# A change to a kernel

A Trainium2 kernel in raw Bass. Each change is traced through the code before it is run; then its result is given, and at the end why.

## The inputs

From the reference program:

~~~python
D_MODEL = 1024
BATCH = 1
SEQ = 512
DEPTH = 1
CHUNK = 64
N_META = 16
META_PAD = (CHUNK - N_META % CHUNK) % CHUNK
RMS_EPS = 1e-6
GLA_HEADS = 4
GLA_DK = D_MODEL // 8
GLA_DV = D_MODEL // 4
GLA_GATE_RANK = 16
GLA_GATE_NORM = 16.0
GLA_QK = GLA_HEADS * GLA_DK
GLA_VW = GLA_HEADS * GLA_DV
SSD_D_INNER = 2 * D_MODEL
SSD_HEADDIM = 64
SSD_HEADS = SSD_D_INNER // SSD_HEADDIM
SSD_GROUPS = 4
SSD_HPG = SSD_HEADS // SSD_GROUPS
SSD_STATE = 128
SSD_CONV = 4
SSD_BC = SSD_GROUPS * SSD_STATE
SSD_XBC = SSD_D_INNER + 2 * SSD_BC
PEER_HEADS = 8
PEER_N_KEYS = 128
PEER_N_EXPERTS = PEER_N_KEYS * PEER_N_KEYS
PEER_KEY_DIM = 256
PEER_HALF = PEER_KEY_DIM // 2
PEER_TOPK = 16
PEER_BLOCK = 256
IN_SPLITS = (GLA_QK, GLA_QK, GLA_VW, GLA_VW, GLA_GATE_RANK, SSD_D_INNER, SSD_XBC, SSD_HEADS, D_MODEL, D_MODEL)
IN_WIDTH = GLA_QK * 2 + GLA_VW * 2 + GLA_GATE_RANK + SSD_D_INNER + SSD_XBC + SSD_HEADS + 2 * D_MODEL
MIX_W = D_MODEL
HEAD_DIM = 64
ATTN_W = MIX_W // 2
def setup_inputs(seed=0):
    out = dict(first_inputs(seed))
    for name, value in second_inputs(seed + 1).items():
        if name != "x":
            out[name + "_2"] = value
    return out
def setup_inputs(seed=0):
    import zlib
    import numpy as np
    out = dict(_drawn_inputs(seed))
    spreads = {}
    factors = {'attn_sinks_2': 5.375,
     'mix_post_norm_2': 3.501,
     'ffn_pre_norm_2': 3.547,
     'conv_b_2': 6.953,
     'ffn_post_norm_2': 4.627}
    for name, (base, spread) in spreads.items():
        noise = np.random.default_rng([zlib.crc32(name.encode()), seed]).standard_normal(out[name].shape)
        drawn = base * np.exp(spread * noise) if base else spread * noise
        out[name] = __import__('jax').numpy.asarray(drawn.astype(out[name].dtype))
    for name, factor in factors.items():
        out[name] = (out[name] * factor).astype(out[name].dtype)
    return out
~~~

## The kernel

This version passes the check below. Parts that the changes do not touch are left out, as marked.

~~~python
from contextlib import ExitStack
import numpy as np
import concourse.bass as bass
from concourse import mybir
F32 = mybir.dt.float32
F32R = mybir.dt.float32r
U32 = mybir.dt.uint32
ALU = mybir.AluOpType
ACT = mybir.ActivationFunctionType
AX = mybir.AxisListType.X
P = 128
D = 1024
KD = D // P
SEQ = 512
META = 16
L = META + SEQ
NB = SEQ // P
# ... lines 18 to 25 left out
A_HEADS, A_HD, KV_HEADS = 8, 64, 2
R_HEADS = 4
# ... lines 28 to 38 left out
CONST_AT, CONST2_AT = places(CONST_W), places(CONST2_W)
# ... lines 40 to 58 left out
    rot = np.zeros((P, P))
# ... lines 60 to 77 left out
        self.banks = ctx.enter_context(nc.psum_tensor("banks", [P, 8, 512], F32))
        self.consts = ctx.enter_context(nc.sbuf_tensor("consts", [P, CONST_N], F32))
        self.consts2 = None
# ... lines 81 to 87 left out
            def _(sp):
                for s in self.in_use:
                    sp.sem_clear(s)
# ... lines 91 to 93 left out
    def const(self, name):
        if name in CONST2_AT:
            a, b = CONST2_AT[name]
            return self.consts2[:, a:b]
        a, b = CONST_AT[name]
        return self.consts[:, a:b]
# ... lines 100 to 103 left out
        def _(sp):
            for to, source in pairs:
                sp.dma_start(to, source).then_inc(loaded, 16)
            sp.wait_ge(loaded, 16 * len(pairs))
# ... lines 108 to 111 left out
        def _(sp):
            sp.dma_start(to, source).then_inc(stored, 16)
            sp.wait_ge(stored, 16)
def norm_phase(k, name, src, dst, weight, groups, tiles, n, add=None):
# ... lines 116 to 118 left out
    squared, square_used, summed, root, recip, scaled = k.sems(name, "squared square_used summed root recip scaled")
    with ExitStack() as ctx:
        sq = ctx.enter_context(nc.sbuf_tensor(f"{name}_sq", [P, 2, n], F32))
        std = ctx.enter_context(nc.sbuf_tensor(f"{name}_std", [P, 2, n], F32))
        rstd = ctx.enter_context(nc.sbuf_tensor(f"{name}_rstd", [P, 2, n], F32))
        eps = ctx.enter_context(nc.sbuf_tensor(f"{name}_eps", [P, 1], F32))
        ones = k.const("ones")
        inv = 1.0 / (tiles * P)
# ... lines 127 to 179 left out
    nc.tensor.matmul(to, w[0], x[0], start=start, stop=False)
    nc.tensor.matmul(to, w[0], x[1], start=False, stop=False)
    return nc.tensor.matmul(to, w[1], x[0], start=False, stop=stop)
# ... lines 183 to 188 left out
        def _(act):
            for t in range(tiles):
                nc.scalar.activation(high[:, t, :], src[:, t, :], ACT.Copy).then_inc(high_done, 1)
        @block.vector
        def _(dve):
            for t in range(tiles):
                dve.wait_ge(high_done, t + 1)
                nc.vector.tensor_tensor(low[:, t, :], src[:, t, :], high[:, t, :].bitcast(F32), ALU.subtract).then_inc(low_done, 1)
# ... lines 197 to 212 left out
        def sb(nm, shape, dt=F32):
            return ctx.enter_context(nc.sbuf_tensor(f"{name}_{nm}", shape, dt))
# ... lines 215 to 233 left out
            def _(pool):
                split_source(pool, nc.gpsimd.tensor_tensor, range(1, kt, 3), x_low_pool)
            @block.sync
            def _(sp):
                with sp.Fori(0, mt // U) as g:
                    for r in range(U):
                        sp.wait_ge(low_done, g * U + (r + 1))
                        sp.dma_start(raw[:, r % raws, :],
                                     w_dram[bass.ds(g * U + r, 1), :, at:at + kt * P].rearrange("a p n -> (a p) n")
                                     ).then_inc(w_in[r % raws], 16)
# ... lines 244 to 248 left out
                        nc.tensor.transpose(turn[:, c * P:(c + 1) * P], source[:, c, 0:P], k.const("ident"))
# ... lines 250 to 291 left out
                def turn(g, first):
                    for r in range(U):
                        split(dve, g, r)
                        if r:
                            finish_tile(dve, g, r - 1)
                        elif not first:
                            finish_tile(dve, g - 1, U - 1)
# ... lines 299 to 361 left out
    SC = GLA_DK ** -0.5
# ... lines 363 to 368 left out
        def sb(n, shape):
            return ctx.enter_context(nc.sbuf_tensor(f"{name}_{n}", shape, F32))
# ... lines 371 to 379 left out
        att, attm = sb("att", [P, NB, P]), sb("attm", [META, META])
        S = sb("S", [P, 8, GLA_DV])
        B = k.banks
        ident, tri = k.const("ident"), k.const("tri16")
# ... lines 384 to 393 left out
            def _(sp):
                with sp.Fori(0, GLA_HEADS) as h:
                    sp.wait_ge(v_done, h + 1)
                    for to, source, arrived in ((raw[:, 0, :], wq, q_in), (raw[:, 1, :], wk, k_in),
                                                (raw[:, 2:4, :].rearrange("p c n -> p (c n)"), wv, v_in)):
                        sp.dma_start(to, source[bass.ds(h, 1)].rearrange("a p n -> (a p) n")).then_inc(arrived, 16)
            @block.gpsimd
            def _(pool):
                with pool.Fori(0, GLA_HEADS) as h:
                    pool.wait_ge(gate_done, h + 1)
                    nc.gpsimd.tensor_copy(gate_h[:], gate_w[:, bass.ds(h * P, P)]).then_inc(head_gate, 1)
# ... lines 405 to 552 left out
    B = k.banks
# ... lines 554 to 558 left out
        def sb(nm):
            return ctx.enter_context(nc.sbuf_tensor(f"{name}_{nm}", [P, n], F32))
# ... lines 561 to 619 left out
                nc.tensor.matmul(B[0:META, 1, m], k.const("ones")[0:META, 0:META], a[0:META, m], start=True, stop=True)
                for half in range(2):
                    nc.tensor.matmul(B[:, 2 + half, 0:nx], k.const(f"half{half}"), a[:, 0:nx], start=True, stop=True)
                nc.tensor.matmul(B[:, 4, 0:SSD_HEADS], k.const("ones")[0:META, :], a[0:META, m], start=True, stop=True
                                 ).then_inc(sums, 1)
def ssd_phase(k, name, hn, w_xbc, conv, skip, dt, acum, e_acum, to_end, e_total, e_total_m, y, spare):
    nc = k.nc
    B = k.banks
# ... lines 628 to 632 left out
     diff, absd, seg, m_ready, kv_done, decayed, state, inter_scaled, y_done, y_tok, y_turned, y_out, passed, passed_pool) = k.sems(
# ... lines 634 to 636 left out
        def sb(n, shape):
            return ctx.enter_context(nc.sbuf_tensor(f"{name}_{n}", shape, F32))
# ... lines 639 to 646 left out
        S, decay = sb("S", [P, 4, H * HD]), sb("decay", [P, H * HD])
        yt = sb("yt", [P, 2, H * HD])
        ident = k.const("ident")
# ... lines 650 to 923 left out
    B = k.banks
# ... lines 925 to 933 left out
        def sb(nm, shape, dt=F32):
            return ctx.enter_context(nc.sbuf_tensor(f"{name}_{nm}", shape, dt))
        raw = sb("raw", [P, RING, KD * P])
        high, low = sb("high", [P, 2, KD * P], F32R), sb("low", [P, 2, KD * P], F32R)
        eps, std, by_token, r_all = sb("eps", [P, 1]), sb("std", [P, NB]), sb("by_token", [P, NB]), sb("r_all", [P, SEQ])
        with nc.Block() as block:
            @block.sync
            def _(sp):
                for m in range(TILES):
                    if m >= RING:
                        sp.wait_ge(low_done, m - RING + 1)
                    sp.dma_start(raw[:, m % RING, :], w_q[m]).then_inc(w_in[m % RING], 16)
# ... lines 946 to 960 left out
                            last = nc.tensor.matmul(B[:, BUF, b:b + 1], total[:, b * P:(b + 1) * P], k.const("ones")[:, 0:1],
                                                    start=True, stop=True)
# ... lines 963 to 971 left out
                    last = nc.tensor.transpose(turned[:, c * P:(c + 1) * P], normed[:, c, 0:P], k.const("ident"))
# ... lines 973 to 1049 left out
        def _(sp):
            for to, source in pairs:
                sp.dma_start(to, source).then_inc(begun, 16)
# ... lines 1053 to 1063 left out
    B = k.banks
# ... lines 1065 to 1083 left out
        def sb(n, shape, dt=F32):
            return ctx.enter_context(nc.sbuf_tensor(f"{name}_{n}", shape, dt))
# ... lines 1086 to 1091 left out
        picked, total = sb("picked", [P, 3, H * TOPK]), sb("total", [P, H])
# ... lines 1093 to 1169 left out
                        last = nc.tensor.transpose(B[:, 4, j * P:(j + 1) * P], picked[:, j, :], k.const("ident"))
# ... lines 1171 to 1191 left out
                        nc.tensor.matmul(iota, k.const("ident"), k.const("iota"), start=True, stop=True)
                        nc.tensor.matmul(iota16, k.const("ident"), k.const("iota16"), start=True, stop=True).then_inc(tables, 1)
# ... lines 1194 to 1219 left out
                    last = nc.tensor.transpose(B[:, c, 0:P], sparse[:, c * P:(c + 1) * P], k.const("ident"))
# ... lines 1221 to 1232 left out
                def copy_out(n):
                    act.wait_ge(spread_done, n + 1)
                    half = n // GROUPS
                    if n % GROUPS == 0 and half:
                        act.wait_ge(w_stored, 16 * STORES * half)
                    i = (n % GROUPS) * PER
                    nc.scalar.activation(out[:, :, i:i + PER], B[:, 2 + n % 2, :].rearrange("p (t n) -> p n t", t=PER), ACT.Copy
                                         ).then_inc(copied, 1)
# ... lines 1241 to 1476 left out
def ssd_out_phase(k, name, w_z, w_up, w_gb, x, y, pair, norm_weight, mixed):
    nc = k.nc
    B = k.banks
# ... lines 1480 to 1494 left out
    with ExitStack() as ctx:
        def sb(nm, shape, dt=F32):
            return ctx.enter_context(nc.sbuf_tensor(f"{name}_{nm}", shape, dt))
        raw = sb("raw", [P, RING, KD * P])
        high, low = sb("high", [P, 2, KD * P], F32R), sb("low", [P, 2, KD * P], F32R)
        silu, sq, std = sb("silu", [P, 2, SEQ]), sb("sq", [P, 4, SEQ]), sb("std", [P, SEQ])
        eps = sb("eps", [P, 1])
        with nc.Block() as block:
            @block.sync
            def _(sp):
                for m in range(END):
                    if m >= RING:
                        sp.wait_ge(low_done, m - RING + 1)
                    sp.dma_start(raw[:, m % RING, :], sources[m]).then_inc(w_in[m % RING], 16)
# ... lines 1509 to 1529 left out
                        nc.tensor.matmul(B[:, BUF + g % 2, :], k.const("ones"), sq[:, 0, :], start=True, stop=True
                                         ).then_inc(square_sum, 1)
# ... lines 1532 to 1579 left out
            def _(dve):
# ... lines 1581 to 1584 left out
                def gate(m):
# ... lines 1586 to 1598 left out
                def scale(t):
                    dve.wait_ge(recip, t // 4 + 1)
                    dve.wait_ge(gated, t + 1)
                    nc.vector.scalar_tensor_tensor(y[:, t, :], y[:, t, :], norm_weight[:, t:t + 1], std[:], ALU.mult, ALU.mult
                                                   ).then_inc(scaled, 1)
# ... lines 1604 to 1630 left out
def gla_out_phase(k, name, w_gout, w_up, w_ga, w_out, x, o, pair, norm_weight, mixed, h):
    nc = k.nc
    B = k.banks
# ... lines 1634 to 1642 left out
    with ExitStack() as ctx:
        def sb(nm, shape, dt=F32):
            return ctx.enter_context(nc.sbuf_tensor(f"{name}_{nm}", shape, dt))
        raw = sb("raw", [P, RING, KD * P])
        high, low = sb("high", [P, 2, KD * P], F32R), sb("low", [P, 2, KD * P], F32R)
        gates, sq, std = sb("gates", [P, 2, SEQ]), sb("sq", [P, KD, SEQ]), sb("std", [P, GLA_HEADS, SEQ])
        eps = sb("eps", [P, 1])
        with nc.Block() as block:
            @block.sync
            def _(sp):
                for m in range(END):
                    if m >= RING:
                        sp.wait_ge(low_done, m - RING + 1)
                    sp.dma_start(raw[:, m % RING, :], sources[m]).then_inc(w_in[m % RING], 16)
# ... lines 1657 to 1675 left out
                            nc.tensor.matmul(B[:, BUF + g, :], k.const("ones"), sq[:, 2 * g, :], start=True, stop=True
                                             ).then_inc(square_sum, 1)
# ... lines 1678 to 1733 left out
            def _(dve):
# ... lines 1735 to 1738 left out
                def gate(m):
# ... lines 1740 to 1745 left out
                def scale(t):
                    dve.wait_ge(recip, t // 2 + 1)
                    dve.wait_ge(gated, min(t + 1, KD))
                    nc.vector.scalar_tensor_tensor(o[:, t, :], o[:, t, :], norm_weight[:, t:t + 1], std[:, t // 2, :], ALU.mult,
                                                   ALU.mult).then_inc(scaled, 1)
# ... lines 1751 to 1754 left out
                def mix(c):
                    dve.wait_ge(psum_read, GA + c + 1)
                    nc.vector.tensor_tensor(gates[:, c % 2, :], gates[:, c % 2, :], o[:, c, :], ALU.mult).then_inc(gate_out, 1)
                    dve.wait_ge(gate_out, c + 1)
                    nc.vector.tensor_tensor(mixed[:, c, :], mixed[:, c, :], gates[:, c % 2, :], ALU.add).then_inc(mixed_sum, 1)
# ... lines 1760 to 1792 left out
def mixer_in_phase(k, name, h, first_norm, second_norm, w_qkg, w_kv, pair, raw, qkg, key, value, loads):
    nc = k.nc
    B = k.banks
    QKG, KEY, VA = 2 * KD, 2 * KD, 2 * KD + 1
    BUF, SLOTS = 5, 4
# ... lines 1798 to 1801 left out
     square_sum, root, recip, spread, spread_out, evicted, scaled, silu_done, values_out, loaded) = k.sems(
# ... lines 1803 to 1807 left out
    with ExitStack() as ctx:
        def sb(nm, shape, dt=F32):
            return ctx.enter_context(nc.sbuf_tensor(f"{name}_{nm}", shape, dt))
        high, low = sb("high", [P, 4, KD, P], F32R), sb("low", [P, 4, KD, P], F32R)
        sq, total = sb("sq", [P, SLOTS, SEQ]), sb("total", [P, 2, SEQ])
        eps, gain, both, square_gain = sb("eps", [P, 2]), sb("gain", [P, KD]), sb("both", [P, KD]), sb("square_gain", [P, KD])
        r_both = sb("r_both", [P, SEQ])
        std, by_token = sb("std", [P, 2, NB]), sb("by_token", [P, 2, NB])
        with nc.Block() as block:
# ... lines 1817 to 1881 left out
            def _(act):
# ... lines 1883 to 1894 left out
                def root_of(i):
                    act.wait_ge(square_sum, i + 1)
                    nc.scalar.activation(std[:, i, :], B[:, 5, i * NB:(i + 1) * NB], ACT.Sqrt, bias=eps[:, 1 - i:2 - i],
                                         scale=1.0 / D).then_inc(root, 1)
# ... lines 1899 to 1929 left out
                for j, banks in ((0, (3, 4)), (1, (0, 1))):
                    act.wait_ge(product, VA + 2 + j)
                    for b in range(NB):
                        at = P + 2 * P * j
                        nc.scalar.activation(value[:, b, at:at + 2 * P], B[:, banks[b // 2], (b % 2) * 2 * P:(b % 2 + 1) * 2 * P],
                                             ACT.Copy, scale=by_token[:, 0, b:b + 1]).then_inc(values_out, 1)
            @block.vector
            def _(dve):
# ... lines 1938 to 1945 left out
                def add_square(i, c):
                    dve.wait_ge((squared, plain_squared)[i], c + 1)
# ... lines 1948 to 1951 left out
                def invert(i):
                    dve.wait_ge(root, i + 1)
                    nc.vector.reciprocal(by_token[:, i, :], std[:, i, :]).then_inc(recip, 1)
# ... lines 1955 to 1962 left out
                def scale(c):
                    if c == 0:
                        dve.wait_ge(spread, 2)
                    nc.vector.scalar_tensor_tensor(h[:, c, :], h[:, c, :], first_norm[:, c:c + 1], B[:, 7, :], ALU.mult, ALU.mult
                                                   ).then_inc(scaled, 1)
                nc.vector.memset(eps[:, 0:1], EPS).then_inc(eps_set, 1)
                nc.vector.memset(eps[:, 1:2], EPS * EPS).then_inc(eps_set, 1)
# ... lines 1970 to 1986 left out
                for m in range(4, QKG + 5):
# ... lines 1988 to 1990 left out
                        for c in (2 * (m - 4), 2 * (m - 4) + 1):
                            if c:
                                add_square(1, c)
                    if m == 11:
                        invert(1)
                    evict(m - 4)
                    if m >= 13:
                        scale(m - 13)
                weight_low(QKG + 5)
def token_mixers_phase(k, name, q, key, value, sinks, out, rq, rkey, gate, rout):
    nc = k.nc
    B = k.banks
    SC, R_SC = A_HD ** -0.5, P ** -0.5
    (q_tile, scored, masked, max_done, exp_done, inv, normed, turned, turned_out, o_done, o_out, sunk) = k.sems(
        name, "q_tile scored masked max_done exp_done inv normed turned turned_out o_done o_out sunk")
    (rotated, cosd, sind, pair, outer, inner_done, att_ready, kz_turned, kz_copied, kv_done, state, v_head, ro_done, ro_out,
     mean_done, centred, squared, var_done, root, r_inv, r_normed, final) = k.sems(
        name, "rotated cosd sind pair outer inner_done att_ready kz_turned kz_copied kv_done state v_head ro_done ro_out "
              "mean_done centred squared var_done root r_inv r_normed final")
    UNITS = [(kv, b) for b in range(NB) for kv in range(KV_HEADS)]
    N = len(UNITS)
    assert R_HEADS == A_HEADS // KV_HEADS
# ... lines 2013 to 2024 stand in the diff
        cos, sin, ones = k.const("cos"), k.const("sin"), k.const("ones")
        blocks = "p (b n) -> p b n"
        def width(b):
            return 2 * P if b else P
        def head(a, h):
            return a[:, bass.ds(h, 1), :].rearrange("p a n -> p (a n)")
        def table(name, h):
            a, _ = CONST2_AT[name]
            return k.consts2[:, bass.ds(h * P + a, P)].unsqueeze(1).to_broadcast([P, NB, P])
# ... lines 2034 to 2225 stand in the diff
    BUF, SLOTS = 4, 4
    FIRST_WEIGHTS = {2: 0, 4: 1}
    (eps_set, x_high, x_low, high_done, low_done, product, copied, squared, added, square_sum, root, recip, spread) = k.sems(
        name, "eps_set x_high x_low high_done low_done product copied squared added square_sum root recip spread")
    w_in = k.sems(name, " ".join(f"w_in{r}" for r in range(RING)))
    with ExitStack() as ctx:
        def sb(nm, shape, dt=F32):
            return ctx.enter_context(nc.sbuf_tensor(f"{name}_{nm}", shape, dt))
        raw = sb("raw", [P, RING, KD * P])
        high, low = sb("high", [P, 2, KD * P], F32R), sb("low", [P, 2, KD * P], F32R)
        sq, total = sb("sq", [P, SLOTS, SEQ]), sb("total", [P, SEQ])
        eps, std, by_token = sb("eps", [P, 1]), sb("std", [P, NB]), sb("by_token", [P, NB])
        with nc.Block() as block:
            @block.sync
            def _(sp):
                for m in range(KD):
                    if m >= RING:
                        sp.wait_ge(low_done, m - RING + 1)
                    sp.dma_start(raw[:, m % RING, :], w_out[m]).then_inc(w_in[m % RING], 16)
            @block.tensor
            def _(pe):
                for m in range(KD):
                    pe.wait_ge(low_done, m + 1)
                    if m >= BUF:
                        pe.wait_ge(squared, m - BUF + 1)
                    for c in range(KD):
                        if m == 0:
                            pe.wait_ge(x_low, c + 1)
                        last = product3(nc, B[:, m % BUF, :], [a[:, m % 2, c * P:(c + 1) * P] for a in (high, low)],
                                        [a[:, c, :] for a in pair], c == 0, c == KD - 1)
                    last.then_inc(product, 1)
                pe.wait_ge(added, KD - 1)
                for b in range(NB):
                    last = nc.tensor.matmul(B[:, BUF, b:b + 1], total[:, b * P:(b + 1) * P], k.const("ones")[:, 0:1],
# ... lines 2260 to 2262 left out
                for b in range(NB):
                    last = nc.tensor.matmul(spread_bank[:, b * P:(b + 1) * P], by_token[:, b:b + 1].to_broadcast([P, P]),
                                            k.const("ident"), start=True, stop=True)
                last.then_inc(spread, 1)
            @block.scalar
            def _(act):
# ... lines 2269 to 2273 left out
                def evict(m):
# ... lines 2275 to 2277 left out
                    nc.scalar.activation(x3[:, m, :], B[:, m % BUF, :], ACT.Copy, scale=post_norm[:, m:m + 1]).then_inc(copied, 1)
                    nc.scalar.activation(total[:] if m == 0 else sq[:, m % SLOTS, :], B[:, m % BUF, :], ACT.Square
                                         ).then_inc(squared, 1)
                for c in range(KD):
                    nc.scalar.activation(pair[0][:, c, :], mix[:, c, :], ACT.Copy).then_inc(x_high, 1)
# ... lines 2283 to 2290 left out
                nc.scalar.activation(std[:], B[:, BUF, 0:NB], ACT.Sqrt, bias=eps[:, 0:1], scale=1.0 / D).then_inc(root, 1)
            @block.vector
            def _(dve):
# ... lines 2294 to 2297 left out
                nc.vector.memset(eps[:], EPS).then_inc(eps_set, 1)
# ... lines 2299 to 2314 left out
def feed_forward_phase(k, name, x2, x3, post_bank, pre_norm, out_norm, pair, w_up, taps, y, w_down, out):
    nc = k.nc
    B = k.banks
    UP, CHUNKS = 2 * FT, 3
    WEIGHTS = UP + CHUNKS * KD
    BUF, SLOTS, LAG = 5, 4, 4
# ... lines 2321 to 2333 left out
    def width(m):
        return KD * P if m < UP or (m - UP) % CHUNKS < 2 else FT * P - 2 * KD * P
    sources = [w_up[m] for m in range(UP)] + [w_down[m, :, j * KD * P:j * KD * P + width(UP + j)]
                                              for m in range(KD) for j in range(CHUNKS)]
    with ExitStack() as ctx:
        def sb(nm, shape, dt=F32):
            return ctx.enter_context(nc.sbuf_tensor(f"{name}_{nm}", shape, dt))
# ... lines 2341 to 2343 left out
        eps, std, by_token = sb("eps", [P, 1]), sb("std", [P, 2, NB]), sb("by_token", [P, 2, NB])
        total = ge[:, 0, :]
# ... lines 2346 to 2366 left out
                        last = nc.tensor.matmul(bank[:, b:b + 1], total[:, b * P:(b + 1) * P], k.const("ones")[:, 0:1],
                                                start=True, stop=True)
# ... lines 2369 to 2541 left out
            def _(pool):
                pool.wait_ge(assembled, KD)
                for c in POOL_ADDS:
                    pool.wait_ge(out_scaled, c + 1)
                    nc.gpsimd.tensor_tensor(x2[:, c, :], x2[:, c, :], x3[:, c, :], ALU.add).then_inc(out_ready_pool, 1)
def tiled(w, width=P):
# ... lines 2548 to 2591 left out
    both = np.concatenate([np.concatenate([np.arange(f * P, f * P + P), D_FF + np.arange(f * P, f * P + P)]) for f in range(FT)])
# ... lines 2593 to 2598 left out
def pair_of(nc, ctx, name, tiles, n):
    return [ctx.enter_context(nc.sbuf_tensor(f"{name}_{part}", [P, tiles, n], F32R)) for part in ("high", "low")]
def first_mixer(k, d, h, ln_ffn, ln_final, mix_pre):
    nc = k.nc
    with ExitStack() as ctx:
        def sb(n, shape):
            return ctx.enter_context(nc.sbuf_tensor(n, shape, F32))
# ... lines 2606 to 2609 left out
        with ExitStack() as scan:
            def sb2(n, shape):
                return scan.enter_context(nc.sbuf_tensor(n, shape, F32))
# ... lines 2613 to 2640 left out
        pair = pair_of(nc, ctx, "mixer", KD, SEQ)
        gla_out_phase(k, "gla_out", d["w_gout"], d["w_up_gla"], d["w_ga"], d["w_out"], x, o_x, pair, gla_norm, mixed_x,
                      h[:, :, META:L])
def first_experts(k, d, hx, ln_ffn):
    nc = k.nc
    with ExitStack() as ctx:
        def sb(n, shape):
            return ctx.enter_context(nc.sbuf_tensor(n, shape, F32))
# ... lines 2649 to 2654 left out
        normed = shared[:, n0:n0 + KD * SEQ].rearrange("p (c n) -> p c n", n=SEQ)
        sq = shared[:, n0 + KD * SEQ:n0 + (KD + 4) * SEQ].rearrange("p (c n) -> p c n", n=SEQ)
# ... lines 2657 to 2670 left out
def second_block(k, d, x2, ln_final, mix_pre, out):
    nc = k.nc
    with ExitStack() as ctx:
        def sb(n, shape):
            return ctx.enter_context(nc.sbuf_tensor(n, shape, F32))
# ... lines 2676 to 2678 left out
        with ExitStack() as inner:
# ... lines 2680 to 2682 left out
            pair = pair_of(nc, inner, "mixer2", KD, SEQ)
            mix = sb2("mix2", [P, KD, SEQ])
            qkg = sb2("qkg", [P, 16, SEQ])
            key, value = sb2("key", [P, SEQ]), sb2("value", [P, NB, 5 * P])
# ... lines 2687 to 2694 left out
        pair = pair_of(nc, ctx, "ffn", KD, SEQ)
# ... lines 2696 to 2719 left out
~~~

## The check

Each version is built for the chip and then run in the instruction-level simulator with its race detector on. The run must end, and the outputs must be finite and agree with the reference within bounds. A version can fail by a data race, a semaphore race, a deadlock, NaN or inf, wrong values, a read of memory that it has not written, or a refusal by the build. The simulator fills memory that was never written with NaN and refuses most reads of bytes that still belong to an earlier tile. The race detector takes semaphore waits and drains, with what follows from them, as order. Queue order serves between TensorE's matmuls and transposes, except in the row-tile case below; on another engine it does not order a compute instruction's write after an earlier compute instruction's read, whatever the distance. It also counts as data races, when nothing orders them, two engines on one PSUM bank and 32-partition quadrant, reads included; two matmuls from different row tiles of one tiling mode into one bank and quadrant; and two Pool instructions in which different Q7 cores both read or both write the same 16 partitions, the cores being counted from each operand's start partition. A wait on an engine's compute instruction covers its earlier compute instructions. Most reads of SBUF or PSUM bytes last written under another tensor's name are refused, padding included.

## Change 1, to the kernel above

~~~diff
--- before.py
+++ after.py
@@ -2013,12 +2013,11 @@
     with ExitStack() as ctx:
         def sb(n, shape):
             return ctx.enter_context(nc.sbuf_tensor(f"{name}_{n}", shape, F32))
-        qt = sb("qt", [P, SEQ])
         sc, pr, pt = sb("sc", [P, 2, 1 + 2 * P]), sb("pr", [P, 2, 1 + 2 * P]), sb("pt", [P, 2, 2 * P])
         nmax, total, rinv = sb("nmax", [P, N]), sb("total", [P, N]), sb("rinv", [P, N])
         tc, ts = sb("tc", [P, 2, SEQ]), sb("ts", [P, 2, SEQ])
         qp, kp, qx, kz = (sb(n, [P, SEQ]) for n in ("qp", "kp", "qx", "kz"))
-        att, kzt, vh = sb("att", [P, SEQ]), sb("kzt", [P, SEQ]), sb("vh", [P, NB, P])
+        att, kzt = sb("att", [P, SEQ]), sb("kzt", [P, SEQ])
         S = sb("S", [P, NB, P])
         o, cent, sq, std, eps = sb("o", [P, SEQ]), sb("cent", [P, SEQ]), sb("sq", [P, SEQ]), sb("std", [P, SEQ]), sb("eps", [P, 1])
         band, ident = k.const("band"), k.const("ident")
@@ -2034,192 +2033,192 @@
         def block(b):
             return slice(b * P, (b + 1) * P)
         with nc.Block() as program:
-            @program.gpsimd
-            def _(pool):
-                with pool.Fori(0, R_HEADS) as t:
-                    pool.wait_ge(scored, t * N + 1)
-                    nc.gpsimd.tensor_copy(qt[:], head(q, t)).then_inc(q_tile, 1)
-                    pool.wait_ge(final, t + 1)
-                    nc.gpsimd.tensor_copy(vh[:], value[:, :, bass.ds(t * P + P, P)]).then_inc(v_head, 1)
             @program.tensor
             def _(pe):
-                pe.sem_inc(scored, 1)
-                with pe.Fori(0, R_HEADS) as t:
-                    def scores(u):
-                        kv, b = UNITS[u]
-                        r = slice(kv * A_HD, kv * A_HD + A_HD)
-                        pe.wait_ge(masked, t * N + u + 1)
-                        nc.tensor.matmul(B[:, u % 2, 0:width(b)], qt[r, block(b)],
-                                         key[r, max(b - 1, 0) * P:(b + 1) * P], start=True, stop=True).then_inc(scored, 1)
-                    def turn(u):
-                        kv, b = UNITS[u]
-                        pe.wait_ge(normed, t * N + u + 1)
-                        if u >= 2:
-                            pe.wait_ge(turned_out, t * N + u - 1)
-                        for j in range(width(b) // P):
-                            last = nc.tensor.transpose(B[:, 2 + u % 2, block(j)], pr[:, u % 2, 1 + j * P:1 + (j + 1) * P], ident)
-                        last.then_inc(turned, 1)
-                    def mix(u):
-                        kv, b = UNITS[u]
-                        pe.wait_ge(turned_out, t * N + u + 1)
-                        if u < 1:
-                            pe.wait_ge(o_out, t + 1)
-                        n = width(b) // P
-                        for j in range(n):
-                            last = nc.tensor.matmul(B[kv * A_HD:kv * A_HD + A_HD, 4, block(b)],
-                                                    value[:, b - n + 1 + j, kv * A_HD:kv * A_HD + A_HD],
-                                                    pt[:, u % 2, block(j)], start=(j == 0), stop=(j == n - 1))
-                        last.then_inc(o_done, 1)
-                    def ret_rotate():
-                        pe.wait_ge(root, t + 1)
-                        nc.tensor.matmul(B[:, 5, :], k.const("rot"), head(rq, t), start=True, stop=True)
-                        nc.tensor.matmul(B[:, 6, :], k.const("rot"), head(rkey, t), start=True, stop=True).then_inc(rotated, 1)
-                    def ret_inner():
-                        pe.wait_ge(pair, t * 2 + 2)
-                        for b in range(NB):
-                            last = nc.tensor.matmul(B[:, 7, block(b)], kp[:, block(b)], qp[:, block(b)], start=True, stop=True)
-                        last.then_inc(inner_done, 1)
-                        pe.wait_ge(outer, t * 2 + 2)
-                        for b in range(NB):
-                            last = nc.tensor.transpose(B[:, 5, block(b)], kz[:, block(b)], ident)
-                        last.then_inc(kz_turned, 1)
-                    def ret_keys_values():
-                        pe.wait_ge(kz_copied, t + 1)
-                        pe.wait_ge(v_head, t + 1)
-                        for b in range(NB - 1):
-                            last = nc.tensor.matmul(B[:, 6, block(b)], kzt[:, block(b)], vh[:, b, :], start=True, stop=True)
-                        last.then_inc(kv_done, 1)
-                    def ret_out():
-                        pe.wait_ge(att_ready, t + 1)
-                        for b in range(NB):
-                            last = nc.tensor.matmul(B[:, 7, block(b)], vh[:, b, :], att[:, block(b)], start=True, stop=(b == 0))
-                            if b:
-                                pe.wait_ge(state, t * 3 + b)
-                                last = nc.tensor.matmul(B[:, 7, block(b)], S[:, b, :], qx[:, block(b)], start=False, stop=True)
-                        last.then_inc(ro_done, 1)
-                    def ret_mean():
-                        pe.wait_ge(ro_out, t + 1)
-                        nc.tensor.matmul(B[:, 5, :], ones, o[:], start=True, stop=True).then_inc(mean_done, 1)
-                    def ret_variance():
-                        pe.wait_ge(squared, t + 1)
-                        nc.tensor.matmul(B[:, 6, :], ones, sq[:], start=True, stop=True).then_inc(var_done, 1)
-                    between = {0: ret_inner, 2: ret_keys_values, 3: ret_out, 4: ret_mean, 5: ret_variance}
-                    ret_rotate()
-                    pe.wait_ge(q_tile, t + 1)
-                    scores(0)
-                    scores(1)
-                    for u in range(N):
-                        turn(u)
-                        if u + 2 < N:
-                            scores(u + 2)
-                        if u:
-                            mix(u - 1)
-                        if u in between:
-                            between[u]()
-                    mix(N - 1)
+                def scores(g):
+                    t, (kv, b) = g // N, UNITS[g % N]
+                    r = slice(kv * A_HD, kv * A_HD + A_HD)
+                    if g >= 2:
+                        pe.wait_ge(masked, g - 1)
+                    nc.tensor.matmul(B[:, g % 2, 0:width(b)], q[r, t, block(b)], key[r, max(b - 1, 0) * P:(b + 1) * P],
+                                     start=True, stop=True).then_inc(scored, 1)
+                def turn(g):
+                    _, b = UNITS[g % N]
+                    pe.wait_ge(normed, g + 1)
+                    if g >= 2:
+                        pe.wait_ge(turned_out, g - 1)
+                    for j in range(width(b) // P):
+                        last = nc.tensor.transpose(B[:, 2 + g % 2, block(j)], pr[:, g % 2, 1 + j * P:1 + (j + 1) * P], ident)
+                    last.then_inc(turned, 1)
+                def mix(g):
+                    t, (kv, b) = g // N, UNITS[g % N]
+                    pe.wait_ge(turned_out, g + 1)
+                    if t and g % N == 0:
+                        pe.wait_ge(o_out, t)
+                    n = width(b) // P
+                    for j in range(n):
+                        last = nc.tensor.matmul(B[kv * A_HD:kv * A_HD + A_HD, 4, block(b)],
+                                                value[:, b - n + 1 + j, kv * A_HD:kv * A_HD + A_HD],
+                                                pt[:, g % 2, block(j)], start=(j == 0), stop=(j == n - 1))
+                    last.then_inc(o_done, 1)
+                def ret_values(t, b):
+                    return value[:, b, P + t * P:P + (t + 1) * P]
+                def ret_rotate(t):
+                    if t:
+                        pe.wait_ge(root, t)
+                    nc.tensor.matmul(B[:, 5, :], k.const("rot"), head(rq, t), start=True, stop=True)
+                    nc.tensor.matmul(B[:, 6, :], k.const("rot"), head(rkey, t), start=True, stop=True).then_inc(rotated, 1)
+                def ret_inner(t):
+                    pe.wait_ge(pair, t * 2 + 2)
+                    for b in range(NB):
+                        last = nc.tensor.matmul(B[:, 7, block(b)], kp[:, block(b)], qp[:, block(b)], start=True, stop=True)
+                    last.then_inc(inner_done, 1)
+                    pe.wait_ge(outer, t * 2 + 2)
+                    for b in range(NB):
+                        last = nc.tensor.transpose(B[:, 5, block(b)], kz[:, block(b)], ident)
+                    last.then_inc(kz_turned, 1)
+                def ret_keys_values(t):
+                    pe.wait_ge(kz_copied, t + 1)
+                    for b in range(NB - 1):
+                        last = nc.tensor.matmul(B[:, 6, block(b)], kzt[:, block(b)], ret_values(t, b), start=True, stop=True)
+                    last.then_inc(kv_done, 1)
+                def ret_out(t):
+                    pe.wait_ge(att_ready, t + 1)
+                    for b in range(NB):
+                        last = nc.tensor.matmul(B[:, 7, block(b)], ret_values(t, b), att[:, block(b)], start=True, stop=(b == 0))
+                        if b:
+                            pe.wait_ge(state, t * 3 + b)
+                            last = nc.tensor.matmul(B[:, 7, block(b)], S[:, b, :], qx[:, block(b)], start=False, stop=True)
+                    last.then_inc(ro_done, 1)
+                def ret_mean(t):
+                    pe.wait_ge(ro_out, t + 1)
+                    nc.tensor.matmul(B[:, 5, :], ones, o[:], start=True, stop=True).then_inc(mean_done, 1)
+                def ret_variance(t):
+                    pe.wait_ge(squared, t + 1)
+                    nc.tensor.matmul(B[:, 6, :], ones, sq[:], start=True, stop=True).then_inc(var_done, 1)
+                between = {0: ret_rotate, 2: ret_inner, 3: ret_keys_values, 4: ret_out, 5: ret_mean, 6: ret_variance}
+                scores(0)
+                scores(1)
+                for g in range(R_HEADS * N):
+                    turn(g)
+                    if g + 2 < R_HEADS * N:
+                        scores(g + 2)
+                    if g:
+                        mix(g - 1)
+                    if g % N in between:
+                        between[g % N](g // N)
+                mix(R_HEADS * N - 1)
             @program.vector
             def _(dve):
-                dve.sem_inc(masked, 2)
                 nc.vector.memset(eps[:], EPS).then_inc(final, 1)
-                with dve.Fori(0, R_HEADS) as t:
-                    def scale(u):
-                        dve.wait_ge(exp_done, t * N + u + 1)
-                        nc.vector.reciprocal(rinv[:, u:u + 1], total[:, u:u + 1]).then_inc(inv, 1)
-                        dve.wait_ge(inv, t * N + u + 1)
-                        n = 1 + width(UNITS[u][1])
-                        nc.vector.tensor_scalar(pr[:, u % 2, 0:n], pr[:, u % 2, 0:n], rinv[:, u:u + 1], None, ALU.mult
-                                                ).then_inc(normed, 1)
-                    def ret_rotate():
-                        for i, (x, s) in enumerate(((rq, 1.0), (rkey, R_SC))):
-                            nc.vector.scalar_tensor_tensor(tc[:, i, :], head(x, t), s, cos, ALU.mult, ALU.mult).then_inc(cosd, 1)
-                        dve.wait_ge(rotated, t + 1)
-                        for i, s in enumerate((1.0, R_SC)):
-                            nc.vector.scalar_tensor_tensor(ts[:, i, :], B[:, 5 + i, :], s, sin, ALU.mult, ALU.mult).then_inc(sind, 1)
-                        dve.wait_ge(cosd, t * 2 + 2)
-                        dve.wait_ge(sind, t * 2 + 2)
-                        for i, to in enumerate((qp, kp)):
-                            nc.vector.tensor_tensor(to[:], tc[:, i, :], ts[:, i, :], ALU.add).then_inc(pair, 1)
-                        dve.wait_ge(pair, t * 2 + 2)
-                        for to, x, by in ((kz, kp, "zeta"), (qx, qp, "xi")):
-                            nc.vector.tensor_tensor(to[:].rearrange(blocks, b=NB), x[:].rearrange(blocks, b=NB), table(by, t), ALU.mult
-                                                    ).then_inc(outer, 1)
-                    def ret_inner():
-                        dve.wait_ge(inner_done, t + 1)
-                        nc.vector.tensor_tensor(att[:].rearrange(blocks, b=NB), B[:, 7, :].rearrange(blocks, b=NB),
-                                                table("dintra", t), ALU.mult).then_inc(att_ready, 1)
-                    def ret_states():
-                        dve.wait_ge(kv_done, t + 1)
-                        nc.vector.tensor_copy(S[:, 1, :], B[:, 6, 0:P]).then_inc(state, 1)
-                        for b in (2, 3):
-                            dve.wait_ge(state, t * 3 + b - 1)
-                            decay = k.consts2[:, bass.ds(t + CONST2_AT["decay"][0], 1)]
-                            nc.vector.scalar_tensor_tensor(S[:, b, :], S[:, b - 1, :], decay, B[:, 6, block(b - 1)],
-                                                           ALU.mult, ALU.add).then_inc(state, 1)
-                    def ret_centre():
-                        dve.wait_ge(mean_done, t + 1)
-                        nc.vector.scalar_tensor_tensor(cent[:], B[:, 5, :], -1.0 / P, o[:], ALU.mult, ALU.add).then_inc(centred, 1)
-                    def ret_finish():
-                        dve.wait_ge(root, t + 2)
-                        nc.vector.reciprocal(std[:], std[:]).then_inc(r_inv, 1)
-                        dve.wait_ge(r_inv, t + 1)
-                        nc.vector.tensor_tensor(cent[:], cent[:], std[:], ALU.mult).then_inc(r_normed, 1)
-                        dve.wait_ge(r_normed, t + 1)
-                        nc.vector.tensor_tensor(head(rout, t), cent[:], head(gate, t), ALU.mult).then_inc(final, 1)
-                    after = {0: ret_rotate, 2: ret_inner, 4: ret_states, 6: ret_centre}
-                    for u, (kv, b) in enumerate(UNITS):
-                        n = width(b)
-                        if u >= 2:
-                            scale(u - 2)
-                        nc.vector.tensor_copy(sc[:, u % 2, 0:1], sinks[:, bass.ds(t + 4 * kv, 1)]).then_inc(sunk, 1)
-                        dve.wait_ge(scored, t * N + u + 2)
-                        nc.vector.scalar_tensor_tensor(sc[:, u % 2, 1:1 + n], B[:, u % 2, 0:n], SC, band[:, 2 * P - n:2 * P],
-                                                       ALU.mult, ALU.add).then_inc(masked, 1)
-                        dve.wait_ge(sunk, t * N + u + 1)
-                        dve.wait_ge(masked, t * N + u + 3)
-                        nc.vector.tensor_reduce(nmax[:, u:u + 1], sc[:, u % 2, 0:1 + n], AX, ALU.max, negate=True
-                                                ).then_inc(max_done, 1)
-                        if u in after:
-                            after[u]()
-                    scale(N - 2)
-                    scale(N - 1)
-                    ret_finish()
+                def scale(t, u):
+                    dve.wait_ge(exp_done, t * N + u + 1)
+                    nc.vector.reciprocal(rinv[:, u:u + 1], total[:, u:u + 1]).then_inc(inv, 1)
+                    dve.wait_ge(inv, t * N + u + 1)
+                    n = 1 + width(UNITS[u][1])
+                    nc.vector.tensor_scalar(pr[:, u % 2, 0:n], pr[:, u % 2, 0:n], rinv[:, u:u + 1], None, ALU.mult
+                                            ).then_inc(normed, 1)
+                def ret_rotate(t):
+                    for i, (x, s) in enumerate(((rq, 1.0), (rkey, R_SC))):
+                        nc.vector.scalar_tensor_tensor(tc[:, i, :], head(x, t), s, cos, ALU.mult, ALU.mult).then_inc(cosd, 1)
+                    dve.wait_ge(rotated, t + 1)
+                    for i, s in enumerate((1.0, R_SC)):
+                        nc.vector.scalar_tensor_tensor(ts[:, i, :], B[:, 5 + i, :], s, sin, ALU.mult, ALU.mult).then_inc(sind, 1)
+                    dve.wait_ge(cosd, t * 2 + 2)
+                    dve.wait_ge(sind, t * 2 + 2)
+                    for i, to in enumerate((qp, kp)):
+                        nc.vector.tensor_tensor(to[:], tc[:, i, :], ts[:, i, :], ALU.add).then_inc(pair, 1)
+                    dve.wait_ge(pair, t * 2 + 2)
+                    for to, x, by in ((kz, kp, "zeta"), (qx, qp, "xi")):
+                        nc.vector.tensor_tensor(to[:].rearrange(blocks, b=NB), x[:].rearrange(blocks, b=NB), table(by, t), ALU.mult
+                                                ).then_inc(outer, 1)
+                def ret_inner(t):
+                    dve.wait_ge(inner_done, t + 1)
+                    nc.vector.tensor_tensor(att[:].rearrange(blocks, b=NB), B[:, 7, :].rearrange(blocks, b=NB),
+                                            table("dintra", t), ALU.mult).then_inc(att_ready, 1)
+                def ret_states(t):
+                    dve.wait_ge(kv_done, t + 1)
+                    nc.vector.tensor_copy(S[:, 1, :], B[:, 6, 0:P]).then_inc(state, 1)
+                    for b in (2, 3):
+                        dve.wait_ge(state, t * 3 + b - 1)
+                        decay = k.consts2[:, bass.ds(t + CONST2_AT["decay"][0], 1)]
+                        nc.vector.scalar_tensor_tensor(S[:, b, :], S[:, b - 1, :], decay, B[:, 6, block(b - 1)],
+                                                       ALU.mult, ALU.add).then_inc(state, 1)
+                def ret_centre(t):
+                    dve.wait_ge(mean_done, t + 1)
+                    nc.vector.scalar_tensor_tensor(cent[:], B[:, 5, :], -1.0 / P, o[:], ALU.mult, ALU.add).then_inc(centred, 1)
+                def ret_finish(t):
+                    dve.wait_ge(root, t + 1)
+                    nc.vector.reciprocal(std[:], std[:]).then_inc(r_inv, 1)
+                    dve.wait_ge(r_inv, t + 1)
+                    nc.vector.tensor_tensor(cent[:], cent[:], std[:], ALU.mult).then_inc(r_normed, 1)
+                    dve.wait_ge(r_normed, t + 1)
+                    nc.vector.tensor_tensor(head(rout, t), cent[:], head(gate, t), ALU.mult).then_inc(final, 1)
+                after = {2: ret_rotate, 4: ret_inner, 5: ret_states, 7: ret_centre}
+                for g in range(R_HEADS * N):
+                    t, u = divmod(g, N)
+                    kv, b = UNITS[u]
+                    n = width(b)
+                    if g >= 2:
+                        scale((g - 2) // N, (g - 2) % N)
+                    nc.vector.tensor_copy(sc[:, u % 2, 0:1], sinks[:, t + 4 * kv:t + 4 * kv + 1]).then_inc(sunk, 1)
+                    dve.wait_ge(scored, g + 1)
+                    nc.vector.scalar_tensor_tensor(sc[:, u % 2, 1:1 + n], B[:, u % 2, 0:n], SC, band[:, 2 * P - n:2 * P],
+                                                   ALU.mult, ALU.add).then_inc(masked, 1)
+                    dve.wait_ge(sunk, g + 1)
+                    dve.wait_ge(masked, g + 1)
+                    nc.vector.tensor_reduce(nmax[:, u:u + 1], sc[:, u % 2, 0:1 + n], AX, ALU.max, negate=True
+                                            ).then_inc(max_done, 1)
+                    if u in after:
+                        after[u](t)
+                    if u == 1 and t:
+                        ret_finish(t - 1)
+                scale(R_HEADS - 1, N - 2)
+                scale(R_HEADS - 1, N - 1)
+                ret_finish(R_HEADS - 1)
             @program.scalar
             def _(act):
-                act.sem_inc(o_out, 1)
-                act.sem_inc(root, 1)
-                with act.Fori(0, R_HEADS) as t:
-                    def copy_turned(u):
-                        n = width(UNITS[u][1])
-                        act.wait_ge(turned, t * N + u + 1)
-                        if u >= 2:
-                            act.wait_ge(o_done, t * N + u - 1)
-                        nc.scalar.activation(pt[:, u % 2, 0:n], B[:, 2 + u % 2, 0:n], ACT.Copy).then_inc(turned_out, 1)
-                    def ret_keys():
-                        act.wait_ge(kz_turned, t + 1)
-                        nc.scalar.activation(kzt[:], B[:, 5, :], ACT.Copy).then_inc(kz_copied, 1)
-                    def ret_out():
-                        act.wait_ge(ro_done, t + 1)
-                        nc.scalar.activation(o[:], B[:, 7, :], ACT.Copy).then_inc(ro_out, 1)
-                    def ret_square():
-                        act.wait_ge(centred, t + 1)
-                        nc.scalar.activation(sq[:], cent[:], ACT.Square).then_inc(squared, 1)
-                    def ret_root():
-                        act.wait_ge(var_done, t + 1)
-                        nc.scalar.activation(std[:], B[:, 6, :], ACT.Sqrt, bias=eps[:, 0:1], scale=1.0 / P).then_inc(root, 1)
-                    after = {2: ret_keys, 5: ret_out, 6: ret_square, 7: ret_root}
-                    for u, (kv, b) in enumerate(UNITS):
-                        n = 1 + width(b)
-                        if u >= 2:
-                            copy_turned(u - 2)
-                        act.wait_ge(max_done, t * N + u + 1)
-                        nc.scalar.activation(pr[:, u % 2, 0:n], sc[:, u % 2, 0:n], ACT.Exp, bias=nmax[:, u:u + 1],
-                                             accum_out=total[:, u:u + 1]).then_inc(exp_done, 1)
-                        if u in after:
-                            after[u]()
-                    copy_turned(N - 2)
-                    copy_turned(N - 1)
-                    act.wait_ge(o_done, t * N + N)
-                    nc.scalar.activation(head(out, t), B[:, 4, :], ACT.Copy).then_inc(o_out, 1)
+                act.wait_ge(final, 1)
+                def copy_turned(g):
+                    n = width(UNITS[g % N][1])
+                    act.wait_ge(turned, g + 1)
+                    if g >= 2:
+                        act.wait_ge(o_done, g - 1)
+                    nc.scalar.activation(pt[:, g % 2, 0:n], B[:, 2 + g % 2, 0:n], ACT.Copy).then_inc(turned_out, 1)
+                def copy_out(t):
+                    act.wait_ge(o_done, (t + 1) * N)
+                    nc.scalar.activation(out[:, t, :], B[:, 4, :], ACT.Copy).then_inc(o_out, 1)
+                def ret_keys(t):
+                    act.wait_ge(kz_turned, t + 1)
+                    nc.scalar.activation(kzt[:], B[:, 5, :], ACT.Copy).then_inc(kz_copied, 1)
+                def ret_out(t):
+                    act.wait_ge(ro_done, t + 1)
+                    nc.scalar.activation(o[:], B[:, 7, :], ACT.Copy).then_inc(ro_out, 1)
+                def ret_square(t):
+                    act.wait_ge(centred, t + 1)
+                    nc.scalar.activation(sq[:], cent[:], ACT.Square).then_inc(squared, 1)
+                def ret_root(t):
+                    act.wait_ge(var_done, t + 1)
+                    nc.scalar.activation(std[:], B[:, 6, :], ACT.Sqrt, bias=eps[:, 0:1], scale=1.0 / P).then_inc(root, 1)
+                after = {4: ret_keys, 6: ret_out, 7: ret_square}
+                for g in range(R_HEADS * N):
+                    t, u = divmod(g, N)
+                    n = 1 + width(UNITS[u][1])
+                    if g >= 2:
+                        copy_turned(g - 2)
+                    if t and u == 2:
+                        copy_out(t - 1)
+                    act.wait_ge(max_done, g + 1)
+                    nc.scalar.activation(pr[:, u % 2, 0:n], sc[:, u % 2, 0:n], ACT.Exp, bias=nmax[:, u:u + 1],
+                                         accum_out=total[:, u:u + 1]).then_inc(exp_done, 1)
+                    if u in after:
+                        after[u](t)
+                    if t and u == 0:
+                        ret_root(t - 1)
+                copy_turned(R_HEADS * N - 2)
+                copy_turned(R_HEADS * N - 1)
+                ret_root(R_HEADS - 1)
+                copy_out(R_HEADS - 1)
 def mixer_out_phase(k, name, w_out, mix, pair, post_norm, x3, spread_bank):
     nc = k.nc
     B = k.banks
~~~

### Trace

1. The diff, hunk by hunk.
 - Allocation: `qt` and `vh` go. `sc`, `pr`, `pt`, `att`, `kzt` and the rest keep their shapes.
 - Pool: the whole program goes, with its `q_tile` and `v_head` increments and its `scored` and `final` waits.
 - PE: `Fori` becomes a Python loop over g = 0..31. The `scored` pre-increment goes. `scores` reads `q[r, t, block(b)]`, and the retention matmuls read `value` directly. `between` becomes {0, 2, 3, 4, 5, 6}. Banks 0 to 7.
 - DVE: the `masked` pre-increment goes. `after` becomes {2, 4, 5, 7}. `ret_finish(t-1)` runs at u == 1 of the next head. `scale` crosses heads.
 - ACT: the `o_out` and `root` pre-increments go, and a wait on `final` is added. `copy_out(t-1)` runs at u == 2, `ret_root(t-1)` at u == 0, and `after` is {4, 6, 7}.

2. Removed waits. Is anything still waiting on `q_tile` or `v_head`? Their PE waits `pe.wait_ge(q_tile, t + 1)` and `pe.wait_ge(v_head, t + 1)` are gone too, so unused semaphores remain and nothing hangs. Every surviving count must fall by its pre-increment:
 - `scored` was t*N+u+2 and is g+1.
 - `masked` was u+3 and is g+1 on DVE. PE had u+1 and now has g-1.
 - `root` was t+2 in `ret_finish` and is t+1. PE had t+1 and now has t.
 - `o_out` was t+1 and is t.
 All agree.

3. New operands. `q[r, t, block(b)]` and `key[r, ...]` both start at partition 0 or 64, as `qt[r, ...]` did. `head(q, t)` read the same bytes before. `ret_values(t, b)` spans columns P+tP to P+(t+1)P; at t=3 it ends at 5P, the width of `value` ("value", [P, NB, 5 * P]). It is the slice that Pool copied. PE may read SBUF. `sinks[:, t + 4 * kv:...]` keeps its index. `out[:, t, :]` names what `head(out, t)` named. SBUF use shrinks.

4. Score banks. UNITS alternates kv, so g%2 equals kv: bank 0 takes only rows 0-63 and bank 1 only rows 64-127. Two row tiles therefore never meet in a bank. `scores(g)` waits `masked` g-1: scores(2) waits 1, which is DVE's read of bank 0 at g=0. scores(31) waits 30, the read at g=29. This closes.

5. Deadlock, first trips. `turn(g)` needs `normed` g+1, from `scale` at DVE trip g+2, so DVE trip g+1 must finish with its extras.
 - turn(0): DVE trip 1 needs scored 2, issued before the loop.
 - turn(1): DVE trip 2 runs `ret_rotate`, needing rotated 1 from PE trip 0. scored 3 also comes from trip 0.
 - PE trip 2, `ret_inner(0)`: pair 2 and outer 2 come from DVE trip 2.
 - turn(3): DVE trip 4 needs inner_done 1 (PE trip 2) and scored 5 (trip 2).
 - PE trip 3: kz_copied 1 comes from ACT trip 4, after Exp(4), which needs max_done 5. DVE emits that before its `ret_inner`. ACT's `copy_turned(2)` needs turned 3 and o_done 1, both issued.
 - turn(4): DVE trip 5 waits kv_done 1 from PE trip 3.

6. Later trips of the head.
 - PE trip 4, `ret_out`: att_ready 1 and state 1, 2, 3 come from DVE trips 4 and 5.
 - PE trip 5, `ret_mean`: ro_out 1 comes from ACT trip 6, which needs max_done 7. DVE trip 6 needs scored 7, from PE trip 4, and `scale(0, 4)` needs exp_done 5.
 - turn(6) needs DVE trip 7, whose `ret_centre` needs mean_done 1 from PE trip 5.
 - PE trip 6, `ret_variance`: squared 1 comes from ACT trip 7 after Exp(7). max_done 8 comes before `ret_centre` on DVE, whose scored 8 came from PE trip 5.
 - ACT trip 7's `copy_turned(5)` needs turned 6 and o_done 4, both earlier.
 No cycle in this head.

7. Head crossing. Does `mix(8)` waiting on o_out 1 block its own producer? ACT trip 10 runs `copy_turned(8)` (turned 9, issued in PE trip 8; o_done 7, mix(6)), then `copy_out(0)` (o_done 8, mix(7) in PE trip 8). PE trip 9 stops at `mix(8)` only after turn(9) and scores(11). ACT trip 9 needs max_done 10, from DVE trip 9, with scored 10 issued in PE trip 7. `turn(8)` needs DVE trip 9, which runs `ret_finish(0)` on root 1. ACT trip 8 supplies it after Exp(8), with var_done 1 from PE trip 6. `ret_rotate(1)` in PE trip 8 waits the same root 1. `turn(9)` needs DVE trip 10, whose `ret_rotate(1)` needs rotated 2, issued in PE trip 8.

8. Tail. turn(31) takes normed 32 from `scale(R_HEADS - 1, N - 1)`, outside the loop, on exp_done 32. ACT's `copy_turned(30)` needs turned 31, and `copy_turned(31)` needs turned 32 and o_done 30. `ret_root(3)` needs var_done 4, from PE trip 30, and squared 4, from ACT trip 31, is already issued. `copy_out(3)` needs o_done 32, from the last `mix`. `ret_finish(3)` needs root 4. All are reached.

9. PSUM banks 5 to 7. Is `ret_rotate(1)` on bank 5 ordered after DVE's `ret_centre(0)`? centred leads to squared, which PE waited in `ret_variance(0)`. Bank 6: `ret_root` is its last reader, and root 1 is waited. `ret_variance` on bank 6 follows `ret_states` by state 3. Bank 7 at `ret_inner(1)`: ACT's `ret_out(0)` read ended at ro_out 1, waited in `ret_mean(0)`. `ret_mean` on bank 5 follows kz_copied, waited earlier on PE. The Trainium skill says matmuls start and complete in program order, so several matmuls under one increment are covered. Each start flag clears a whole bank on its quadrants, yet each accumulation pair in banks 4 and 7 is issued back to back, so no open group is cleared.

10. SBUF rings. `sc[:, u%2]` is rewritten at g after `scale(g-2)` waited exp_done g-1, which also follows DVE's own reduce through max_done. `pr` is rewritten by Exp(g) after turned g-1, and that turned follows normed. `pt` is rewritten after o_done g-1. `nmax`, `total` and `rinv` recur after eight trips and sit behind the same chains.

11. Deferred finish. `cent` is read by the last op of `ret_finish(t-1)` at u=1 and rewritten by `ret_centre(t)` at u=7, both on DVE, where queue order does not serve. Is there a round trip? At u=2 DVE increments max_done after that read. Exp waits it, and DVE then waits exp_done in `scale`. The wait on max_done covers the earlier read, so the rewrite is ordered. `std`: `ret_root(t)` writes it at g = 8(t+1), after ACT waited max_done 8t+9, which covers `ret_finish(t-1)` at g = 8t+1. `cent` overwritten in `ret_finish` follows ACT's square, since root lies later on ACT.

12. Retention buffers across heads. `qp`, `kp`, `kz` and `qx` are rewritten at the next u=2. DVE has by then waited mean_done, which PE issues after `ret_out` and `ret_inner`. DVE's own reads of `kp` and `qp` ended before outer, which PE waited. `tc` and `ts` readers are covered by `pair`. `att` and `S` readers precede ro_done. `kzt`: ACT waited ro_done after kv_done. `o`: ACT waited centred, behind mean_done. `sq`: `ret_root` waited var_done.

13. `eps` and `final`. `act.wait_ge(final, 1)` is met by the memset, the first increment on the only incrementing engine. It orders `eps` before Sqrt.

14. Forecast. No fault was found. The riskiest new accesses are the deferred `cent` and `std` reads, closed by `act.wait_ge(max_done, g + 1)` and `dve.wait_ge(exp_done, t * N + u + 1)`, and bank 4 across heads, closed by `pe.wait_ge(o_out, t)`. The version should pass; the residue is how the builder treats constant arguments to `bass.ds`, which the printed helpers leave in place.

Verdict before the run: it passes the check (chance of passing: 90 in 100).

### Result

The version passed the check. It also gave the right result on a Trainium2 chip.

## Why change 1 passed

A near version failed with a data race:

~~~text
PsumBankConflict: PSUM bank conflict (core 0): PE WRITE(banks) and the earlier Activation READ(banks) both use PSUM bank 4, partitions 64-95, and nothing orders them: the earlier instruction is Activation instruction #1286 and engine PE is only synchronized with Activation instructions through #1283.
Prior Instruction I-17547 : ACT Activation wait:S[mixers_o_done]>=4 out=[dt.float32@mix2_set:[[4096, 128], [1, 256]]] in=[dt.float32@banks_set+2048:[[4096, 128], [1, 256]], 0, 1, 0] func=ActivationFunctionType.Copy  update:S[mixers_o_out]++1
[cut]
~~~

From that version to this one:

~~~diff
--- before.py
+++ after.py
@@ -2054,6 +2054,6 @@
                     t, (kv, b) = g // N, UNITS[g % N]
                     pe.wait_ge(turned_out, g + 1)
-                    if t and g % N in (0, N // 2):
-                        pe.wait_ge(o_out, 2 * t - 1 + (g % N) // (N // 2))
+                    if t and g % N == 0:
+                        pe.wait_ge(o_out, t)
                     n = width(b) // P
                     for j in range(n):
@@ -2186,8 +2186,7 @@
                         act.wait_ge(o_done, g - 1)
                     nc.scalar.activation(pt[:, g % 2, 0:n], B[:, 2 + g % 2, 0:n], ACT.Copy).then_inc(turned_out, 1)
-                def copy_out(t, part):
-                    half = slice(part * SEQ // 2, (part + 1) * SEQ // 2)
-                    act.wait_ge(o_done, t * N + (part + 1) * N // 2)
-                    nc.scalar.activation(out[:, t, half], B[:, 4, half], ACT.Copy).then_inc(o_out, 1)
+                def copy_out(t):
+                    act.wait_ge(o_done, (t + 1) * N)
+                    nc.scalar.activation(out[:, t, :], B[:, 4, :], ACT.Copy).then_inc(o_out, 1)
                 def ret_keys(t):
                     act.wait_ge(kz_turned, t + 1)
@@ -2208,4 +2207,6 @@
                     if g >= 2:
                         copy_turned(g - 2)
+                    if t and u == 2:
+                        copy_out(t - 1)
                     act.wait_ge(max_done, g + 1)
                     nc.scalar.activation(pr[:, u % 2, 0:n], sc[:, u % 2, 0:n], ACT.Exp, bias=nmax[:, u:u + 1],
@@ -2215,12 +2216,8 @@
                     if t and u == 0:
                         ret_root(t - 1)
-                    if t and u == 3:
-                        copy_out(t - 1, 1)
-                    if u == 7:
-                        copy_out(t, 0)
                 copy_turned(R_HEADS * N - 2)
                 copy_turned(R_HEADS * N - 1)
                 ret_root(R_HEADS - 1)
-                copy_out(R_HEADS - 1, 1)
+                copy_out(R_HEADS - 1)
 def mixer_out_phase(k, name, w_out, mix, pair, post_norm, x3, spread_bank):
     nc = k.nc
~~~

`copy_out(t)` reads all of PSUM bank 4 on ACT while PE's `mix` writes that bank. Two lines keep them apart. `act.wait_ge(o_done, (t + 1) * N)` holds the read until all eight mixes of the head are done. `pe.wait_ge(o_out, t)` at `g % N == 0` holds the next head's first mix, and PE order carries that to `mix(9)` on partitions 64 to 127.

The near version split the read by columns. `copy_out(0, 0)` waited only for `o_done` 4, the value in the message, and read columns 0 to 255. `mix(5)` writes columns 256 to 383 of the same bank from partition 64. It waits only for `turned_out` 6, given by `copy_turned(5)`.

On ACT in trip 7 the order was `copy_turned(5)`, `Exp`, `ret_square`, `copy_out(0, 0)`. The message gives PE synchronized through #1283 and the read as #1286, three later, which fits. The writer was likely `mix(5)`, since its instruction is cut; `mix(6)` waits for `turned_out` 7, issued after the copy.

The rule is in the message and in the Trainium skill's PSUM page: two engines collide by bank and 32-partition quadrant, even at disjoint columns. The near version's `copy_out(t - 1, 1)` at `u == 3` had the same opening against `mix(9)`; not run separately.

The trace in hindsight. The forecast was right. Step 7 decided it: `copy_out(0)` waits for `o_done` 8, given by `mix(7)`, and `mix(8)` waits for `o_out` 1. It used those counts for deadlock, and step 14 named bank 4 across heads with `pe.wait_ge(o_out, t)` as the closing line. The full-head `o_done` wait, which the near version's first half-copy `copy_out(t, 0)` lacked, was counted but not named as protection against a bank conflict.

The result settles step 14's doubt about constant arguments to `bass.ds`: the build took them. The chip result was given separately and was right too.

To carry over. When a read of a PSUM bank is moved or split while TensorE still writes that bank, check order by bank and 32-partition quadrant, not by columns: the read must wait for every earlier write there, and the next write for the read.
